# A change to a kernel

A Trainium2 kernel in Tile for eight cores. Each change is traced through the code before it is run; then its result is given, and at the end why.

## The inputs

From the reference program:

~~~python
D_MODEL = 1024
BATCH = 1
SEQ = 512
DEPTH = 2
N_EVEN = (DEPTH + 1) // 2
N_ODD = DEPTH // 2
EPS = 1e-6
S5_WIDTH = D_MODEL // 2
S5_GROUP = 16
S5_GROUPS = S5_WIDTH // S5_GROUP
S5_STATE = 64
DT_MIN = 1e-3
DT_MAX = 1e-1
SWA_HEADS = 8
SWA_HEAD_DIM = 64
SWA_WIDTH = SWA_HEADS * SWA_HEAD_DIM
DILATED_CONFIGS = ((128, 1), (512, 4), (2048, 16))
SWA_BLOCK = 128
ROPE_THETA = 10000.0
EVEN_IN = S5_WIDTH + 3 * SWA_WIDTH
EVEN_MIX = S5_WIDTH + SWA_WIDTH
MLSTM_HEADS = 8
MLSTM_HEAD_DIM = D_MODEL // MLSTM_HEADS
MLSTM_WIDTH = MLSTM_HEADS * MLSTM_HEAD_DIM
MLSTM_CHUNK = 64
CONV_WIDTH = 4
ODD_IN = 4 * MLSTM_WIDTH + 2 * MLSTM_HEADS
MLP_HIDDEN = 4 * D_MODEL
kernel_name = 'hybrid_s5_dilated_swa_mlstm_trunk'
~~~

The reference program's inputs, by name, type and shape, before any split over the cores:

~~~text
x: bfloat16 [1, 512, 1024]
norm_mix_g: bfloat16 [2, 1024]
norm_mlp_g: bfloat16 [2, 1024]
mlp_w1: bfloat16 [2, 1024, 4096]
mlp_w2: bfloat16 [2, 4096, 1024]
ev_w_in: bfloat16 [1, 1024, 2048]
s5_a_re: bfloat16 [1, 32, 64]
s5_a_im: bfloat16 [1, 32, 64]
s5_log_dt: bfloat16 [1, 32]
s5_b_re: bfloat16 [1, 32, 64, 16]
s5_b_im: bfloat16 [1, 32, 64, 16]
s5_c_re: bfloat16 [1, 32, 16, 64]
s5_c_im: bfloat16 [1, 32, 16, 64]
s5_d: bfloat16 [1, 512]
s5_w_glu: bfloat16 [1, 512, 512]
swa_q_g: bfloat16 [1, 64]
swa_k_g: bfloat16 [1, 64]
ev_w_out: bfloat16 [1, 1024, 1024]
od_w_in: bfloat16 [1, 1024, 4112]
od_b_gates: bfloat16 [1, 16]
od_conv_w: bfloat16 [1, 4, 2048]
od_conv_b: bfloat16 [1, 2048]
od_head_g: bfloat16 [1, 1024]
od_w_out: bfloat16 [1, 1024, 1024]
~~~

## The kernel

This version passes the check below.

~~~python
import math
import numpy as np
import ml_dtypes
import concourse.bass as bass
from concourse import mybir
ALL = ("core_a", "core_b", "hbm")
AF = mybir.ActivationFunctionType
OP = mybir.AluOpType
F32 = mybir.dt.float32
BF = mybir.dt.bfloat16
AX = mybir.AxisListType
GROUPS = [list(range(8))]
EPS = 1e-6
TWO_PI = 6.283185
SIN_SET = "silu_and_others"
GELU_SET = "gelu_apprx_tanh_and_others"
XP = ((0, 2), (2, 4), (4, 6), (6, 8))
PIECES = ((0, 3), (3, 5), (5, 7), (7, 8))
NP = len(PIECES)
def input_shard_spec():
    return {
        "mlp_w1": (None, None, ALL),
        "mlp_w2": (None, ALL, None),
        "s5_a_re": (None, ALL, None),
        "s5_a_im": (None, ALL, None),
        "s5_log_dt": (None, ALL),
        "s5_b_re": (None, ALL, None, None),
        "s5_b_im": (None, ALL, None, None),
        "s5_c_re": (None, ALL, None, None),
        "s5_c_im": (None, ALL, None, None),
        "s5_d": (None, ALL),
        "s5_w_glu": (None, None, ALL),
        "od_head_g": (None, ALL),
    }
def _tables():
    ident = np.eye(128)
    p = np.arange(128)[:, None]
    j = np.arange(512)[None, :]
    mult = lambda d: ((d >= 0) & (d <= 128)) * 1.0 + ((d >= 0) & (d % 4 == 0)) * 1.0 + ((d >= 0) & (d % 16 == 0)) * 1.0
    mb = np.where(mult(p - (j - 384)) > 0, 0.0, -1e30)
    f = np.arange(128)[None, :]
    ctr = np.concatenate([mult(128 * (3 - m) + f - p) for m in range(4)], axis=1)
    rot = np.zeros((128, 128))
    for m in range(128):
        if m % 64 < 32:
            rot[m + 32, m] = -1.0
        else:
            rot[m - 32, m] = 1.0
    blk = (np.arange(128)[:, None] // 64 == np.arange(128)[None, :] // 64) / 64.0
    inv = 10000.0 ** (-np.arange(0, 64, 2) / 64.0)
    ang = inv[np.arange(128) % 32][:, None] * np.arange(512)[None, :]
    tb = np.concatenate([ident, rot, blk], axis=1).astype(ml_dtypes.bfloat16)
    tm = np.concatenate([mb, ctr], axis=1).astype(ml_dtypes.bfloat16)
    um = np.where(f < p, 1e30, 0.0)
    idx = np.concatenate([np.arange(9), 8.0 * np.arange(1, 65)])[None, :] * np.ones((128, 1))
    ti = np.concatenate([um, idx], axis=1).astype(np.float32)
    tf = np.concatenate([np.cos(ang), np.sin(ang)], axis=1).astype(np.float32)
    return tb, tm, ti, tf
def kernel(tc, ins, outs):
    nc = tc.nc
    out = outs[0]
    V, S, G, T, SY = nc.vector, nc.scalar, nc.gpsimd, nc.tensor, nc.sync
    tbl_b, tbl_m, tbl_i, tbl_f = _tables()
    tb_d = nc.inline_tensor(tbl_b, name="ktb")
    tm_d = nc.inline_tensor(tbl_m, name="ktm")
    ti_d = nc.inline_tensor(tbl_i, name="kti")
    tf_d = nc.inline_tensor(tbl_f, name="ktf")
    pid = nc.sync.partition_id()
    with tc.sbuf_pool(name="sb", bufs=1) as sb, tc.psum_pool(name="pp", bufs=1) as pp:
        cnt = [0]
        PERS = ("ye",)
        cur = [sb]
        def open_pool(name):
            guard = tc.sbuf_pool(name=name, bufs=1, reuse_waits="tile")
            cur[0] = guard.__enter__()
            return guard
        SHARED = {"xa3": 1, "xa2": 6, "xa1": 1, "snd3": 1, "snd2": 2, "snd1": 1, "rcv3": 1, "rcv2": 2, "rcv1": 1, "xs3": 1, "xs2": 4, "xs1": 1, "xf3": 1, "xf2": 2, "xf1": 1, "yr": 1, "wout": 2, "rl": 2, "h": 4, "tt": 4, "sq": 1, "ln": 1, "r": 4, "xn": 2, "cm": 4, "cmg": 4, "w1_": 1, "w2_": 1}
        def st(shape, dt=F32, nm="t"):
            cnt[0] += 1
            if nm in SHARED:
                return sb.tile(shape, dt, name=f"{nm}{cnt[0]}", tag=nm, bufs=SHARED[nm])
            pool = sb if nm in PERS else cur[0]
            return pool.tile(shape, dt, name=f"{nm}{cnt[0]}")
        def ps(shape=(128, 512), dt=F32, tag="ps", bufs=8):
            cnt[0] += 1
            return pp.tile(list(shape), dt, name=f"ps{cnt[0]}", tag=tag, bufs=bufs)
        ev = open_pool("ev")
        xt = st([128, 4, 1024], BF, "xt")
        tb = sb.tile([128, tbl_b.shape[1]], BF, name="tb")
        for t in range(4):
            SY.dma_start(out=xt[:, t, :], in_=ins["x"][0, t * 128:(t + 1) * 128, :])
            if t == 0:
                SY.dma_start(out=tb[:], in_=tb_d[:, :])
        idt = sb.tile([128, tbl_i.shape[1]], F32, name="idt")
        G.dma_start(out=idt[:], in_=ti_d[:, :])
        prm = st([16, 128], BF, "prm")
        abf = st([128, 2, 2], BF, "abf")
        prm2 = st([29, 128], BF, "prm2")
        flat = lambda n: ins[n][:, :, :].flatten()
        rows = lambda a: a.rearrange("(r p) -> r p", p=128)
        with nc.allow_non_contiguous_dma(reason="small parameter columns"):
            for i, n in enumerate(("s5_a_re", "s5_a_im")):
                S.dma_start(out=abf[:, i, :], in_=flat(n).rearrange("(j p) -> p j", p=128))
        ldt = st([128, 2], BF, "ldt")
        for g in range(2):
            src = ins["s5_log_dt"][0, :].rearrange("(j g) -> g j", g=2)[g:g + 1, :]
            G.dma_start(out=ldt[g * 64:(g + 1) * 64, :], in_=src.broadcast_to([64, 2]))
        G.dma_start(out=prm[0:16, :], in_=rows(ins["norm_mix_g"][:, :].flatten()))
        braw = st([128, 2, 2, 16], BF, "braw")
        craw = st([64, 2, 2, 64], BF, "craw")
        for i, n in enumerate(("re", "im")):
            G.dma_start(out=craw[:, i, 0, :], in_=ins["s5_c_" + n][0, :, :, :].rearrange("g c s -> (g c) s"))
        for i, n in enumerate(("re", "im")):
            G.dma_start(out=braw[:, i], in_=ins["s5_b_" + n][:, :, :, :].flatten().rearrange("(j p c) -> p j c", p=128, c=16))
        G.dma_start(out=prm2[27:28, 0:64], in_=ins["swa_q_g"][0:1, :])
        G.dma_start(out=prm2[27:28, 64:128], in_=ins["swa_k_g"][0:1, :])
        for h in range(2):
            G.dma_start(out=prm2[28:29, h * 64:(h + 1) * 64], in_=ins["s5_d"][0:1, :])
        win = st([128, 8, 256], BF, "win")
        wsrc = ins["ev_w_in"][0, :, :].rearrange("(k p) c -> p k c", p=128)
        for i, b0 in ((2, 0), (3, 1536), (0, 512), (1, 1024)):
            SY.dma_start(out=win[:, :, i * 64:(i + 1) * 64], in_=wsrc[:, :, bass.ds(pid * 64 + b0, 64)])
        SY.dma_start(out=prm2[0:16, :], in_=rows(ins["norm_mlp_g"][:, :].flatten()))
        SY.dma_start(out=prm2[16:17, :], in_=ins["od_head_g"][0:1, :])
        for i in range(2):
            SY.dma_start(out=prm2[17 + 5 * i:21 + 5 * i, :], in_=ins["od_conv_w"][0, :, bass.ds(pid * 128 + 1024 * i, 128)])
            SY.dma_start(out=prm2[21 + 5 * i:22 + 5 * i, :], in_=ins["od_conv_b"][0:1, bass.ds(pid * 128 + 1024 * i, 128)])
        tf = st([128, tbl_f.shape[1]], F32, "tf")
        SY.dma_start(out=tf[:], in_=tf_d[:, :])
        tm = st([128, tbl_m.shape[1]], BF, "tm")
        SY.dma_start(out=tm[:], in_=tm_d[:, :])
        xo = st([64, 1024], BF, "xo")
        SY.dma_start(out=xo[:], in_=ins["x"][0, bass.ds(pid * 64, 64), :])
        ident, rot0, blk64 = tb[:, 0:128], tb[:, 128:256], tb[:, 256:384]
        maskb, ctr = tm[:, 0:512], tm[:, 512:1024].rearrange("p (m f) -> p m f", m=4)
        cosr, sinr = tf[:, 0:512], tf[:, 512:1024]
        um, idx = idt[:, 0:128], idt[:, 128:201]
        DEP = mybir.DependencyInfo(mybir.DependencyClass.Sync, mybir.DependencyReason.DATA)
        chain = []
        def load(o, i, after=None, depth=3):
            d = SY.dma_start(out=o, in_=i)
            if after is not None:
                tc.add_manual_dep(d.ins, after.ins.name, DEP, reason="phase gate")
            if len(chain) >= depth:
                tc.add_manual_dep(d.ins, chain[-depth].ins.name, DEP, reason="few loads in flight")
            chain.append(d)
        def load_wout(w, src, halves, after):
            n = 128 // halves
            for r in range(0, 8, halves):
                for h in range(halves):
                    a = h * 512 + r * n
                    load(w[h * n:(h + 1) * n, r:r + halves, :], src[a:a + n * halves, :].rearrange("(r p) d -> p r d", p=n), after)
        def load_w1(l, after):
            w1 = st([128, 8, 512], BF, "w1_")
            for h in range(4):
                load(w1[:, h * 2:(h + 1) * 2], ins["mlp_w1"][l, h * 256:(h + 1) * 256, :].rearrange("(k p) f -> p k f", p=128), after)
            return w1
        def load_w2(l, after):
            w2 = st([128, 4, 1024], BF, "w2_")
            for h in range(4):
                load(w2[:, h], ins["mlp_w2"][l, h * 128:(h + 1) * 128, :], after)
            return w2
        prT = sb.tile([128, 20], F32, name="prT")
        pr2 = sb.tile([128, 29], F32, name="pr2")
        gbf = sb.tile([128, 4, 8], BF, name="gbf")
        ones = sb.tile([128, 128], BF, name="ones")
        V.memset(ones[:], 1.0)
        onesm = sb.tile([128, 128], BF, name="onesm")
        V.memset(onesm[:], 1.0 / 128.0)
        epsb = sb.tile([128, 1], F32, name="epsb")
        V.memset(epsb[:], EPS)
        lneps = sb.tile([128, 1], F32, name="lneps")
        V.memset(lneps[:], math.log(EPS))
        on32 = sb.tile([128, 128], F32, name="on32")
        V.memset(on32[:], 1.0)
        MAN = {mybir.EngineType.PE, mybir.EngineType.Activation, mybir.EngineType.DVE}
        def coll(o, i, **kw):
            with tc.collective(replica_groups=GROUPS, shared_outs=[o], sems=1) as cc:
                (recv,) = cc.sems
                inc = cc.remote_dma_broadcast_einops(o, i, remote_sem=recv, **kw)
                cc.wait_inc(recv, inc, acquire=[o])
        def fold_gain(E, w, g, a=0, b=8):
            for k in range(a, b):
                E.tensor_scalar(out=w[:, k], in0=w[:, k], scalar1=g[:, k:k + 1], scalar2=None, op0=OP.mult)
        NOSYNC = mybir.DependencyInfo(mybir.DependencyClass.NoSync, mybir.DependencyReason.DATA)
        def table(after, name="natural_log_exp_and_others"):
            t = nc.scalar.preload_act_table_set(name)
            if after is not None:
                tc.add_manual_dep(t.ins, after.ins.name, NOSYNC, reason="table order")
            return t
        sq_box = []
        def rms(xT, power):
            sq = st([128, 8, 64], BF, "sq")
            sq_box.append(sq)
            S.activation(out=sq[:], in_=xT[:], func=AF.Square)
            p = ps((128, 64))
            for k in range(8):
                T.matmul(p[:], ones[:], sq[:, k, :], start=(k == 0), stop=(k == 7))
            ln = st([128, 64], F32, "ln")
            S.activation(out=ln[:], in_=p[:], func=AF.Ln, scale=1.0 / 1024, bias=epsb[:])
            r = st([128, 64], F32, "r")
            S.activation(out=r[:], in_=ln[:], func=AF.Exp, scale=power)
            return r
        def warm(n):
            p = ps()
            for _ in range(n):
                T.matmul(p[:, 0:384], ident, tb[:], start=True, stop=True)
        def bcast(cc, sem, o, i, **kw):
            return cc.remote_dma_broadcast_einops(o, i, remote_sem=sem, **kw)
        def xa_set(pieces):
            return [st([128, 8, b - a, 64], BF, f"xa{b - a}") for a, b in pieces]
        def block(outs_, sems):
            return tc.collective(replica_groups=GROUPS, shared_outs=outs_, sems=sems)
        PAT_X = dict(repeat="R p b f -> S p R b f")
        PAT_Y = dict(rearrange="R p S f -> S p R f")
        def rhs(xa, k, pieces=XP):
            for i, (a, b) in enumerate(pieces):
                if a <= k < b:
                    return xa[i][:, :, k - a, :]
        def v8(p):
            return p.rearrange("p (r f) -> p r f", r=8)
        xbd = st([128, 2, 2, 8, 64], BF, "xbd")
        clb = st([128, 2, 2, 9, 64], BF, "clb")
        V.memset(xbd[:], 0.0)
        V.memset(clb[:], 0.0)
        va = st([128, 4, 128], BF, "va")
        V.memset(va[:, :, 0:64], 1.0)
        wglu = sb.tile([128, 8, 64], BF, name="wglu")
        V.memset(wglu[64:128], 0.0)
        dd = st([128, 64], BF, "dd")
        V.memset(dd[:], 0.0)
        xaT = st([128, 4, 8, 128], BF, "xaT")
        def cmul(E, orr, oi, a_r, a_i, b_r, b_i, shape, neg_im=False):
            t = [st(shape, F32, "cmg" if E is G else "cm") for _ in range(4)]
            E.tensor_mul(t[0][:], a_r, b_r)
            E.tensor_mul(t[1][:], a_i, b_i)
            E.tensor_sub(orr, t[0][:], t[1][:])
            E.tensor_mul(t[2][:], a_r, b_i)
            E.tensor_mul(t[3][:], a_i, b_r)
            if neg_im:
                E.tensor_add(t[2][:], t[2][:], t[3][:])
                E.tensor_scalar(out=oi, in0=t[2][:], scalar1=-1.0, scalar2=0.0, op0=OP.mult, op1=OP.add)
            else:
                E.tensor_add(oi, t[2][:], t[3][:])
        def x_transpose(t):
            p = ps((128, 8, 128), BF)
            for k in range(8):
                T.transpose(p[:, k, :], xt[:, t, k * 128:(k + 1) * 128], ident)
            return p
        def x_evac(t, p):
            V.tensor_copy(out=xaT[:, t], in_=p[:])
        def gram(t):
            for k in range(8):
                T.matmul(gr[:, t, :], xaT[:, t, k, :], xaT[:, t, k, :], start=(k == 0), stop=(k == 7))
        manual = tc.manual_schedule(engines=MAN)
        manual.__enter__()
        table(None)
        pw0 = ps()
        for _ in range(14):
            T.matmul(pw0[:, 0:128], ones[:], ones[:], start=True, stop=True)
        gr = ps((128, 4, 128))
        p0 = x_transpose(0)
        a32 = st([128, 3, 2], F32, "a32")
        V.tensor_copy(out=a32[:, 2, :], in_=ldt[:])
        V.tensor_copy(out=a32[:, 0:2, :], in_=abf[:])
        dt = st([128, 2], F32, "dt")
        S.activation(out=dt[:], in_=a32[:, 2, :], func=AF.Exp)
        gmix = [prT[:, 4:12], prT[:, 12:20]]
        gbf0 = gbf[:, 0, :]
        p1 = x_transpose(1)
        pprm1 = ps((128, 64), BF)
        T.transpose(pprm1[:, 0:16], prm[:], ident[0:16, 0:16])
        p2 = x_transpose(2)
        k0, k1, k2, kr, ki = (st([128, 2], F32, "kk") for _ in range(5))
        x_evac(0, p0)
        ar = st([128, 2], F32, "ar")
        V.tensor_mul(ar[:], a32[:, 0, :], dt[:])
        th = st([128, 2], F32, "th")
        V.scalar_tensor_tensor(out=th[:], in0=a32[:, 1, :], scalar=1.0 / (2 * math.pi), in1=dt[:], op0=OP.mult, op1=OP.mult)
        ex = st([128, 2, 9], F32, "ex")
        for j in range(2):
            S.activation(out=ex[:, j, :], in_=idx[:, 0:9], func=AF.Exp, scale=ar[:, j:j + 1])
        table(None, SIN_SET)
        ph = st([128, 2, 2, 73], F32, "ph")
        for j in range(2):
            V.tensor_scalar(out=ph[:, 0, j, :], in0=idx, scalar1=th[:, j:j + 1], scalar2=None, op0=OP.mult)
        V.tensor_scalar(out=ph[:, 1], in0=ph[:, 0], scalar1=0.25, scalar2=None, op0=OP.add)
        rd = st([128, 2, 2, 73], F32, "rd")
        MAGIC = 12582912.0
        V.tensor_scalar(out=rd[:], in0=ph[:], scalar1=MAGIC, scalar2=MAGIC, op0=OP.add, op1=OP.subtract)
        V.tensor_sub(ph[:], ph[:], rd[:])
        sc = st([128, 2, 2, 73], F32, "sc")
        S.activation(out=sc[:], in_=ph[:], func=AF.Sin, scale=TWO_PI)
        V.tensor_copy(out=prT[:, 4:20], in_=pprm1[:, 0:16])
        V.tensor_copy(out=gbf0, in_=gmix[0])
        x_evac(1, p1)
        p3 = x_transpose(3)
        x_evac(2, p2)
        V.tensor_mul(k0[:], a32[:, 0, :], a32[:, 0, :])
        V.tensor_mul(k1[:], a32[:, 1, :], a32[:, 1, :])
        V.tensor_add(k0[:], k0[:], k1[:])
        V.reciprocal(out=k2[:], in_=k0[:])
        S.activation(out=xaT[:, 3], in_=p3[:], func=AF.Copy)
        G.tensor_copy(out=craw[:, :, 1, :], in_=craw[:, :, 0, :])
        wuv = win[:, :, 128:256]
        for h in range(2):
            G.tensor_tensor(out=wuv[:, 4 * h:4 * h + 4], in0=win[:, 4 * h:4 * h + 4, 128:256], in1=gbf0[:, 4 * h:4 * h + 4].unsqueeze(2).broadcast_to([128, 4, 128]), op=OP.mult)
        gram(0)
        gram(1)
        pc = ps((128, 2, 64), BF)
        for i in range(2):
            T.transpose(pc[:, i, :], craw[:, i].rearrange("p a b -> p (a b)"), ident[0:64, 0:64])
        cc32 = st([128, 2, 2, 16], F32, "cc32")
        for g in range(2):
            S.activation(out=cc32[g * 64:(g + 1) * 64], in_=pc[g * 64:(g + 1) * 64].rearrange("p i (j g c) -> p i j g c", j=2, g=2)[:, :, :, g, :], func=AF.Copy)
        whi = st([128, 8, 128], BF, "whi")
        table(None)
        lp = st([128, 2, 2, 9], F32, "lp")
        V.tensor_mul(lp[:, 0], ex[:], sc[:, 1, :, 0:9])
        V.tensor_mul(lp[:, 1], ex[:], sc[:, 0, :, 0:9])
        gram(2)
        gram(3)
        rho = st([128, 2, 2, 64], F32, "rho")
        rotc, rots = sc[:, 1, :, 9:73], sc[:, 0, :, 9:73]
        lpb = lambda i, a, b: lp[:, i, :, a:b].unsqueeze(3).broadcast_to([128, 2, b - a, 16])
        bbb = lambda i, n: i.unsqueeze(2).broadcast_to([128, 2, n, 16])
        clc = st([128, 2, 2, 9, 16], BF, "clc")
        cmul(G, clc[:, 0], clc[:, 1], lpb(0, 0, 9), lpb(1, 0, 9), bbb(cc32[:, 0], 9), bbb(cc32[:, 1], 9), [128, 2, 9, 16], neg_im=True)
        lr1 = st([128, 2], F32, "lr1")
        V.tensor_scalar(out=lr1[:], in0=lp[:, 0, :, 1], scalar1=-1.0, scalar2=None, op0=OP.add)
        li = lp[:, 1, :, 1]
        k3, k4 = st([128, 2], F32, "k3"), st([128, 2], F32, "k4")
        V.tensor_mul(k1[:], li, a32[:, 1, :])
        V.tensor_mul(k3[:], li, a32[:, 0, :])
        V.tensor_mul(k0[:], lr1[:], a32[:, 0, :])
        V.tensor_mul(k4[:], lr1[:], a32[:, 1, :])
        V.tensor_add(kr[:], k0[:], k1[:])
        V.tensor_sub(ki[:], k3[:], k4[:])
        V.tensor_mul(kr[:], kr[:], k2[:])
        V.tensor_mul(ki[:], ki[:], k2[:])
        gm = cur[0].tile([128, 4, 128], F32, name="gm", tag="f2", bufs=2)
        V.tensor_tensor(out=gm[:], in0=gr[:], in1=ident.unsqueeze(1).broadcast_to([128, 4, 128]), op=OP.mult)
        bb = st([128, 2, 2, 16], F32, "bb")
        bc2 = lambda a: a.unsqueeze(2).broadcast_to([128, 2, 16])
        b32 = st([128, 2, 2, 16], F32, "b32")
        V.tensor_copy(out=b32[:], in_=braw[:])
        cmul(V, bb[:, 0], bb[:, 1], bc2(kr[:]), bc2(ki[:]), b32[:, 0], b32[:, 1], [128, 2, 16])
        for k in (6, 7):
            V.tensor_scalar(out=whi[:, k], in0=win[:, k, 0:128], scalar1=gmix[0][:, k:k + 1], scalar2=None, op0=OP.mult)
        xc = st([128, 2, 2, 8, 16], BF, "xc")
        cmul(V, xc[:, 0], xc[:, 1], lpb(0, 0, 8), lpb(1, 0, 8), bbb(bb[:, 0], 8), bbb(bb[:, 1], 8), [128, 2, 8, 16])
        for g in range(2):
            h = slice(g * 64, (g + 1) * 64)
            for j in range(2):
                c0 = (2 * j + g) * 16
                V.tensor_copy(out=xbd[h, :, j, :, c0:c0 + 16], in_=xc[h, :, j])
                clb_i = G.tensor_copy(out=clb[h, :, j, :, c0:c0 + 16], in_=clc[h, :, j])
        for k in range(5):
            S.activation(out=whi[:, k], in_=win[:, k, 0:128], func=AF.Copy, scale=gmix[0][:, k:k + 1])
        v4 = lambda p: p.rearrange("p (t f) -> p t f", t=4)
        pu = ps()
        for k in range(4):
            m0 = T.matmul(v4(pu[:]), wuv[:, k, :], xaT[:, :, k, :], start=(k == 0), stop=False)
        prb = ps()
        T.matmul(prb[:], on32[:], gm[:].rearrange("p t f -> p (t f)"), start=True, stop=True)
        rb0t = st([128, 512], F32, "rb0t")
        S.activation(out=rb0t[:], in_=prb[:], func=AF.Ln, scale=1.0 / 1024, bias=epsb[:])
        S.activation(out=rb0t[:], in_=rb0t[:], func=AF.Exp, scale=-0.5)
        rb0 = rb0t[:]
        S.activation(out=whi[:, 5], in_=win[:, 5, 0:128], func=AF.Copy, scale=gmix[0][:, 5:6])
        for k in range(4, 8):
            T.matmul(v4(pu[:]), wuv[:, k, :], xaT[:, :, k, :], start=False, stop=(k == 7))
        def make_wlo(E, a, b):
            for k in range(a, b):
                E.scalar_tensor_tensor(out=wlo[:, k], in0=win[:, k, 0:128], scalar=gmix[0][:, k:k + 1], in1=whi[:, k], op0=OP.mult, op1=OP.subtract)
        wst = st([64, 2, 2, 8, 128], BF, "wst")
        uv = st([128, 512], BF, "uv")
        wlo = st([128, 8, 128], BF, "wlo")
        pk = ps()
        pq = ps()
        for k in range(8):
            T.matmul(v4(pq[:]), whi[:, k, :], xaT[:, :, k, :], start=(k == 0), stop=False)
        pws = {}
        V.tensor_mul(uv[:], pu[:], rb0)
        for n, (i, j) in enumerate(((0, 0), (1, 0), (0, 1), (1, 1))):
            pws[i, j] = ps((64, 8, 128), BF)
            for l in range(8):
                T.transpose(pws[i, j][:, l, :], xbd[:, i, j, 7 - l, :], ident)
            if n % 2 == 0:
                V.tensor_copy(out=wst[:, i, j], in_=pws[i, j][:])
            else:
                S.activation(out=wst[:, i, j], in_=pws[i, j][:], func=AF.Copy)
        make_wlo(V, 0, 4)
        wl32 = cur[0].tile([128, 4, 128], F32, name="wl32", tag="f2", bufs=2)
        G.tensor_tensor(out=wl32[:], in0=win[:, 4:8, 0:128], in1=gmix[0][:, 4:8].unsqueeze(2).broadcast_to([128, 4, 128]), op=OP.mult)
        G.tensor_tensor(out=wlo[:, 4:8], in0=wl32[:], in1=whi[:, 4:8], op=OP.subtract)
        load(wglu[0:64], ins["s5_w_glu"][0, :, :].rearrange("(r p) c -> p r c", p=64), m0)
        wout_e = st([128, 8, 1024], BF, "wout")
        load_wout(wout_e, ins["ev_w_out"][0, :, :], 2, m0)
        w1_0 = load_w1(0, m0)
        w2_0 = load_w2(0, m0)
        pprm2 = ps((128, 64), BF)
        T.transpose(pprm2[:, 0:29], prm2[:], ident[0:29, 0:29])
        V.tensor_copy(out=pr2[:], in_=pprm2[:, 0:29])
        gmlp = [pr2[:, 0:8], pr2[:, 8:16]]
        for i in range(2):
            z = G.tensor_copy(out=rho[:, i], in_=ex[:, :, 8:9].broadcast_to([128, 2, 64]))
            tc.add_manual_dep(z.ins, clb_i.ins.name, NOSYNC, reason="after the S5 constants")
        G.memset(rho[:, :, :, 0:1], 0.0)
        V.tensor_scalar(out=dd[0:64, :], in0=ident[0:64, 0:64], scalar1=pr2[0:64, 28:29], scalar2=None, op0=OP.mult)
        g32 = st([128, 1], F32, "g32")
        V.tensor_copy(out=g32[64:128, :], in_=pr2[64:128, 27:28])
        V.tensor_scalar(out=g32[0:64, :], in0=pr2[0:64, 27:28], scalar1=0.125, scalar2=None, op0=OP.mult)
        cosg = cosr
        rotg = st([128, 128], F32, "rotg")
        z = G.tensor_scalar(out=rotg[:], in0=rot0, scalar1=g32[:], scalar2=None, op0=OP.mult)
        rotg_i = G.tensor_scalar(out=cosg, in0=cosr, scalar1=g32[:], scalar2=None, op0=OP.mult)
        tc.add_manual_dep(rotg_i.ins, z.ins.name, NOSYNC, reason="rotation first")
        qT = st([128, 512], F32, "qT")
        kT = st([128, 512], F32, "kT")
        yall = st([128, 8, 512], BF, "wout")
        for t in (qT, kT):
            z = G.memset(t[64:128, :], 0.0)
            tc.add_manual_dep(z.ins, clb_i.ins.name, NOSYNC, reason="after the S5 constants")
        yz = G.memset(yall[64:128], 0.0)
        tc.add_manual_dep(yz.ins, rotg_i.ins.name, NOSYNC, reason="after the rotation weights")
        u3 = uv[:].rearrange("p (c l) -> p c l", l=8)
        pvs = ps((128, 2, 2, 64))
        for i in range(2):
            for j in range(2):
                for l in range(8):
                    T.matmul(pvs[:, i, j, :], wst[:, i, j, l, :], u3[0:64, :, l], start=(l == 0), stop=(l == 7))
        for k in range(8):
            T.matmul(v4(pq[:]), wlo[:, k, :], xaT[:, :, k, :], start=False, stop=(k == 7))
        for lag in range(8):
            o = pk[0:64, lag * 64:(lag + 1) * 64]
            n = 0
            for i in range(2):
                for j in range(2):
                    n += 1
                    T.matmul(o, xbd[:, i, j, lag, :], clb[:, i, j, 0, :], start=(n == 1), stop=(n == 4 and lag > 0))
            if lag == 0:
                T.matmul(o, dd[:], ident[:, 0:64], start=False, stop=True)
        rc = rotc.unsqueeze(1).broadcast_to([128, 2, 2, 64])
        rsn = rots.unsqueeze(1).broadcast_to([128, 2, 2, 64])
        ma, mb_, vm, zz = (st([128, 2, 2, 64], F32, "s5t") for _ in range(4))
        V.tensor_mul(ma[:], pvs[:], rc)
        V.tensor_mul(mb_[:], pvs[:], rsn)
        V.tensor_add(vm[:, 0], ma[:, 0], mb_[:, 1])
        V.tensor_sub(vm[:, 1], ma[:, 1], mb_[:, 0])
        fl = lambda a: a.rearrange("p i j c -> p (i j c)")
        V.tensor_tensor_scan(out=fl(zz[:]), data0=fl(rho[:]), data1=fl(vm[:]), initial=0.0, op0=OP.mult, op1=OP.add)
        qk = st([128, 512], F32, "qk")
        V.tensor_mul(qk[:], pq[:], rb0)
        qsq = st([128, 512], BF, "qsq")
        S.activation(out=qsq[:], in_=qk[:], func=AF.Square)
        kall = st([64, 8, 64], BF, "kall")
        S.activation(out=kall[:], in_=pk[0:64].rearrange("p (l c) -> p l c", l=8), func=AF.Copy)
        na, nb = ma, mb_
        V.tensor_mul(na[:], zz[:], rc)
        V.tensor_mul(nb[:], zz[:], rsn)
        ss = st([128, 2, 2, 64], BF, "ss")
        V.tensor_sub(ss[:, 0], na[:, 0], nb[:, 1])
        V.tensor_add(ss[:, 1], na[:, 1], nb[:, 0])
        pv = ps((128, 4, 128), BF)
        pr = ps()
        T.matmul(pr[:], rotg[:], qk[:], start=True, stop=True)
        pm = ps()
        T.matmul(pm[:], blk64, qsq[:], start=True, stop=True)
        lnq = cur[0].tile([128, 512], F32, name="lnq", tag="f2", bufs=2)
        S.activation(out=lnq[:], in_=pm[:], func=AF.Ln, bias=epsb[:])
        rsq = lnq
        S.activation(out=rsq[:], in_=lnq[:], func=AF.Exp, scale=-0.5)
        for t in range(4):
            T.transpose(pv[:, t, :], uv[:, t * 128:(t + 1) * 128], ident)
        S.activation(out=va[:, :, 64:128], in_=pv[:, :, 64:128], func=AF.Copy)
        t1 = st([128, 512], F32, "t1")
        V.tensor_mul(t1[:], qk[:], cosg)
        py = ps()
        py3 = py[0:64, :].rearrange("p (c l) -> p c l", l=8)
        for lag in range(8):
            T.matmul(py3[:, :, lag:8], kall[:, lag, :], u3[0:64, :, 0:8 - lag], start=(lag == 0), stop=False, skip_group_check=True)
        n = 0
        for l in range(8):
            for i in range(2):
                for j in range(2):
                    n += 1
                    T.matmul(py3[:, 1:64, l], clb[:, i, j, l + 1, :], ss[:, i, j, 0:63], start=False, stop=(n == 32), skip_group_check=True)
        t2 = cur[0].tile([128, 512], F32, name="t2", tag="f2", bufs=2)
        for a in (0, 256):
            c = slice(a, a + 256)
            V.tensor_mul(t2[:, c], pr[:, c], sinr[:, c])
            V.tensor_add(t1[:, c], t1[:, c], t2[:, c])
            V.tensor_mul(qT[0:64, c], t1[0:64, c], rsq[0:64, c])
            V.tensor_mul(kT[0:64, c], t1[64:128, c], rsq[64:128, c])
        ya = st([64, 512], BF, "ya")
        table(None, GELU_SET)
        S.activation(out=ya[:], in_=py[0:64, :], func=AF.Gelu_apprx_tanh)
        table(None)
        negm = st([128, 4], F32, "negm")
        pes, pscs = [], []
        def scores(q):
            kn = (q + 1) * 128
            psc = ps()
            T.matmul(psc[:, 0:kn], qT[:, q * 128:kn], kT[:, 0:kn], start=True, stop=False)
            T.matmul(psc[:, 0:kn], ident, maskb[:, 384 - 128 * q:512], start=False, stop=True)
            V.tensor_reduce(out=negm[:, q:q + 1], in_=psc[:, 0:kn], axis=AX.X, op=OP.max, negate=True)
            pe = st([128, 4, 128], BF, "pe")
            S.activation(out=pe[:, 0:q + 1, :].rearrange("p a b -> p (a b)"), in_=psc[:, 0:kn], func=AF.Exp, bias=negm[:, q:q + 1])
            pes.append(pe)
        pTs = {}
        def turn(q):
            ppt = ps((128, 4, 128), BF)
            for k in range(q + 1):
                T.transpose(ppt[:, k, :], pes[q][:, k, :], ident)
            pTs[q] = cur[0].tile([128, 4, 128], BF, name=f"pT{q}", tag="pT", bufs=3)
            V.tensor_mul(pTs[q][:, 0:q + 1, :], ppt[:, 0:q + 1, :], ctr[:, 3 - q:4, :])
        def weigh(q):
            for k in range(q + 1):
                T.matmul(po[:, q * 128:(q + 1) * 128], va[:, k, :], pTs[q][:, k, :], start=(k == 0), stop=(k == q))
        def glu(a, b):
            for r in range(a, b):
                T.matmul(pz[0:64, :], wglu[:, r, :], yall[:, r, :], start=(r == 0), stop=(r == 7))
        ye = st([128, 512], BF, "ye")
        rcd = cur[0].tile([128, 512], F32, name="rcd", tag="f2", bufs=2)
        def normalize(a, b):
            S.activation(out=rcd[0:64, a:b], in_=po[0:64, a:b], func=AF.Ln)
            S.activation(out=rcd[64:128, a:b], in_=rcd[0:64, a:b], func=AF.Exp, scale=-1.0)
            V.tensor_mul(ye[64:128, a:b], po[64:128, a:b], rcd[64:128, a:b])
        scores(0)
        scores(1)
        yr = st([128, 8, 64], BF, "yr")
        xa1 = xa_set(XP)
        blk_a = block([yall[0:64], yr[:]] + [x[:] for x in xa1], 2 + NP)
        cc = blk_a.__enter__()
        n = bcast(cc, cc.sems[0], yall[0:64], ya[:], repeat="R p f -> S p R f")
        cc.wait_inc(cc.sems[0], n, acquire=[yall[0:64]])
        po = ps()
        scores(2)
        scores(3)
        turn(0)
        turn(1)
        pz = ps()
        glu(0, 4)
        weigh(0)
        weigh(1)
        glu(4, 8)
        normalize(0, 256)
        tz = cur[0].tile([64, 512], F32, name="tz", tag="f2", bufs=2)
        V.tensor_scalar(out=tz[:], in0=pz[0:64, :], scalar1=-43.0, scalar2=None, op0=OP.max)
        turn(2)
        turn(3)
        S.activation(out=tz[:], in_=tz[:], func=AF.Exp, scale=-1.0)
        S.activation(out=tz[:], in_=tz[:], func=AF.Ln, bias=1.0)
        tb16 = cur[0].tile([64, 512], BF, name="tb16", tag="pT", bufs=3)
        S.activation(out=tb16[:], in_=tz[:], func=AF.Exp, scale=-1.0)
        fold_gain(V, w1_0, gmlp[0], 0, 4)
        pt0 = ps((128, 8, 64), BF)
        for k in range(4):
            T.transpose(pt0[:, k, :], xo[:, k * 128:(k + 1) * 128], ident[0:64, 0:64])
        weigh(2)
        weigh(3)
        for k in range(4, 8):
            T.transpose(pt0[:, k, :], xo[:, k * 128:(k + 1) * 128], ident[0:64, 0:64])
        V.tensor_mul(ye[0:64, :], tb16[:], ya[:])
        normalize(256, 512)
        x0T = sb.tile([128, 8, 64], F32, name="x0T")
        warm(9)
        V.tensor_copy(out=x0T[:], in_=pt0[:])
        fold_gain(V, w1_0, gmlp[0], 4, 8)
        manual.__exit__(None, None, None)
        def out_proj(cc, sems, y, yr, w, xT, xa, keep=None):
            n = bcast(cc, sems[0], yr[:], y[:].rearrange("p (s f) -> p s f", s=8), **PAT_Y)
            cc.wait_inc(sems[0], n, acquire=[yr[:]])
            xn = st([128, 8, 64], F32, "xn")
            inc = []
            for i, (a, b) in enumerate(XP):
                p = ps((128, b - a, 64))
                for d in range(a, b):
                    for r in range(8):
                        T.matmul(p[:, d - a, :], w[:, r, d * 128:(d + 1) * 128], yr[:, r, :], start=(r == 0), stop=(r == 7))
                xs = st([128, b - a, 64], BF, f"xs{b - a}")
                V.tensor_add(xs[:], p[:], xT[:, a:b, :])
                if keep is not None:
                    keep.append(xs)
                if i >= 2:
                    cc.wait_inc(sems[i - 1], inc[i - 2], acquire=[xa[i - 2][:]])
                inc.append(bcast(cc, sems[1 + i], xa[i][:], xs[:], **PAT_X))
                V.tensor_add(xn[:, a:b, :], p[:], xT[:, a:b, :])
            for i in (NP - 2, NP - 1):
                cc.wait_inc(sems[1 + i], inc[i], acquire=[xa[i][:]])
            return xn
        def mlp(xa, w1, w2, rcvs, cc, hook, before_last, mid, between, tail):
            sems = cc.sems
            pz = [ps() for _ in range(4)]
            for a, b in XP[:-1]:
                for k in range(a, b):
                    for m in range(4):
                        mm = T.matmul(v8(pz[m][:]), w1[:, k, m * 128:(m + 1) * 128], rhs(xa, k), start=(k == 0), stop=False)
                        if k + m == 0 and hook:
                            hook(mm)
            before_last()
            hs = []
            for m in range(4):
                for k in range(*XP[-1]):
                    T.matmul(v8(pz[m][:]), w1[:, k, m * 128:(m + 1) * 128], rhs(xa, k), start=False, stop=(k == 7))
                rl = st([128, 512], F32, "rl")
                S.activation(out=rl[:], in_=pz[m][:], func=AF.Relu)
                h = st([128, 512], BF, "h")
                V.tensor_mul(h[:], pz[m][:], rl[:])
                hs.append(h)
            def w2_piece(i):
                a, b = PIECES[i]
                snd = st([128, 8, b - a, 64], BF, f"snd{b - a}")
                pb = [ps() for _ in range(a, b)]
                if i == 0:
                    for m in range(4):
                        for d in range(a, b):
                            T.matmul(pb[d - a][:], w2[:, m, d * 128:(d + 1) * 128], hs[m][:], start=(m == 0), stop=(m == 3))
                for d in range(a, b):
                    if i > 0:
                        for m in range(4):
                            T.matmul(pb[d - a][:], w2[:, m, d * 128:(d + 1) * 128], hs[m][:], start=(m == 0), stop=(m == 3))
                    if d in (0, 2, 4, 6, 7):
                        S.activation(out=snd[:, :, d - a, :], in_=v8(pb[d - a][:]), func=AF.Copy)
                    else:
                        V.tensor_copy(out=snd[:, :, d - a, :], in_=v8(pb[d - a][:]))
                    between(d)
                return bcast(cc, sems[i], rcvs[i][:], snd[:], rearrange="R p S b f -> S p R b f")
            n = [w2_piece(0)]
            mid()
            n.append(w2_piece(1))
            for i in range(2, NP):
                cc.wait_inc(sems[i - 2], n[i - 2], acquire=[rcvs[i - 2][:]])
                n.append(w2_piece(i))
            tail(n)
        def rcv_set():
            return [st([128, 8, b - a, 64], BF, f"rcv{b - a}") for a, b in PIECES]
        manual = tc.manual_schedule(engines=MAN)
        manual.__enter__()
        x1T = out_proj(cc, cc.sems[1:2 + NP], ye, yr, wout_e, x0T, xa1)
        blk_a.__exit__(None, None, None)
        ev.__exit__(None, None, None)
        cur[0] = sb
        od = open_pool("od")
        owin = st([128, 8, 4, 128], BF, "owin")
        wg = st([128, 8, 2], BF, "wg")
        bg = st([128, 1], BF, "bg")
        def load_odd(mm):
            osrc = ins["od_w_in"][0, :, :].rearrange("(k p) c -> p k c", p=128)
            with nc.allow_non_contiguous_dma(reason="gate columns"):
                for i in range(2):
                    load(wg[:, :, i:i + 1], osrc[:, :, bass.ds(pid + 4096 + 8 * i, 1)], mm)
                    load(bg[i * 64:(i + 1) * 64, 0:1], ins["od_b_gates"][0:1, bass.ds(pid + 8 * i, 1)].broadcast_to([64, 1]))
            for h in range(2):
                for i in range(4):
                    load(owin[:, h * 4:(h + 1) * 4, i, :], osrc[:, h * 4:(h + 1) * 4, bass.ds(pid * 128 + i * 1024, 128)])
        wgr = st([128, 8, 2, 64], BF, "wgr")
        cdg = st([128, 2, 4, 128], BF, "cdg")
        cb = [pr2[:, 21:22], pr2[:, 26:27]]
        bg32 = st([128, 1], F32, "bg32")
        r1_box = []
        def stat1():
            r1_box.append(rms(x1T, -1.0))
        def odd_constants():
            wgf = st([128, 8, 2], F32, "wgf")
            G.tensor_tensor(out=wgf[:], in0=wg[:], in1=gmix[1].unsqueeze(2).broadcast_to([128, 8, 2]), op=OP.mult)
            G.tensor_copy(out=wgr[:], in_=wgf[:].unsqueeze(3).broadcast_to([128, 8, 2, 64]))
            G.tensor_copy(out=bg32[:], in_=bg[:, 0:1])
            for i in range(2):
                for j in range(4):
                    G.tensor_scalar(out=cdg[:, i, j, :], in0=ident, scalar1=pr2[:, 17 + 5 * i + j:18 + 5 * i + j], scalar2=None, op0=OP.mult)
        xa2 = xa_set(PIECES)
        rbc = st([128, 8, 64], F32, "rbc")
        rcv0 = rcv_set()
        blk_b = block([o[:] for o in rcv0] + [x[:] for x in xa2] + [rbc[:]], 2 * NP + 1)
        cc = blk_b.__enter__()
        x2T = st([128, 8, 64], F32, "xn")
        incx = []
        wg2 = wgr[:].rearrange("p k i c -> p k (i c)")
        ws = [wg2, owin[:, :, 0], owin[:, :, 1], owin[:, :, 2], owin[:, :, 3]]
        pj = []
        def inproj(m, a, b):
            for k in range(a, b):
                mm = T.matmul(v8(pj[m][:]), ws[m][:, k, :], rhs(xa2, k, PIECES), start=(k == 0), stop=(k == 7))
            return mm
        red = {}
        sq2 = st([128, 8, 64], BF, "sq")
        def reduce_mm(rcv, i):
            a, b = PIECES[i]
            red[i] = ps((128, b - a, 64))
            for r in range(8):
                T.matmul(red[i][:], ident, rcv[i][:, r], start=(r == 0), stop=(r == 7))
        def scale_add(i, r1, xT, o):
            a, b = PIECES[i]
            t = st([128, b - a, 64], F32, "tt")
            V.tensor_mul(t[:], red[i][:], r1[:].unsqueeze(1).broadcast_to([128, b - a, 64]))
            V.tensor_add(o[:], t[:], xT[:, a:b, :])
            return t
        def keep_x2(i, t):
            a, b = PIECES[i]
            V.tensor_add(x2T[:, a:b, :], t[:], x1T[:, a:b, :])
            S.activation(out=sq2[:, a:b, :], in_=x2T[:, a:b, :], func=AF.Square)
        nx = []
        def send_x2(i):
            a, b = PIECES[i]
            xs = st([128, b - a, 64], BF, f"xs{b - a}")
            t = scale_add(i, r1_box[0], x1T, xs)
            nx.append(bcast(cc, cc.sems[NP + i], xa2[i][:], xs[:], **PAT_X))
            return t
        def got_x2(i):
            cc.wait_inc(cc.sems[NP + i], nx[i], acquire=[xa2[i][:]])
        ts = []
        def between_0(d):
            if d == 5:
                reduce_mm(rcv0, 0)
            if d == 6:
                ts.append(send_x2(0))
        def rcv_last(rcvs, i, n):
            cc.wait_inc(cc.sems[i], n[i], acquire=[rcvs[i][:]])
        def tail_x2(n):
            pj.extend(ps() for _ in range(3))
            reduce_mm(rcv0, 1)
            ts.append(send_x2(1))
            rcv_last(rcv0, 2, n)
            reduce_mm(rcv0, 2)
            ts.append(send_x2(2))
            for i in range(3):
                keep_x2(i, ts[i])
            got_x2(0)
            inproj(0, 0, 3)
            rcv_last(rcv0, 3, n)
            reduce_mm(rcv0, 3)
            a, b = PIECES[3]
            t = st([128, b - a, 64], F32, "tt")
            V.tensor_mul(t[:], red[3][:], r1_box[0][:].unsqueeze(1).broadcast_to([128, b - a, 64]))
            keep_x2(3, t)
            xs = st([128, b - a, 64], BF, "xs1")
            V.tensor_add(xs[:], t[:], x1T[:, a:b, :])
            nx.append(bcast(cc, cc.sems[NP + 3], xa2[3][:], xs[:], **PAT_X))
            pr2s = ps((128, 64))
            for k in range(8):
                T.matmul(pr2s[:], ones[:], sq2[:, k, :], start=(k == 0), stop=(k == 7))
            inproj(1, 0, 3)
            ln = st([128, 64], F32, "ln")
            S.activation(out=ln[:], in_=pr2s[:], func=AF.Ln, scale=1.0 / 1024, bias=epsb[:])
            r2 = st([128, 64], F32, "r")
            S.activation(out=r2[:], in_=ln[:], func=AF.Exp, scale=-0.5)
            got_x2(1)
            inproj(0, 3, 5)
            got_x2(2)
            inproj(0, 5, 7)
            nr = bcast(cc, cc.sems[2 * NP], rbc[:], r2[:], repeat="R p f -> S p R f")
            got_x2(3)
            inproj(0, 7, 8)
            inproj(1, 3, 8)
            tail_box.append(inproj(2, 0, 8))
            cc.wait_inc(cc.sems[2 * NP], nr, acquire=[rbc[:]])
            pj.extend(ps() for _ in range(2))
            pj.extend(ps() for _ in range(2))
        def fold_owin(a, b):
            for k in range(a, b):
                V.tensor_scalar(out=owin[:, k], in0=owin[:, k], scalar1=gmix[1][:, k:k + 1], scalar2=None, op0=OP.mult)
        def before_last_0():
            stat1()
            odd_constants()
        def mid_0():
            fold_owin(0, 8)
        tail_box = []
        mlp(xa1, w1_0, w2_0, rcv0, cc, load_odd, before_last_0, mid_0, between_0, tail_x2)
        blk_b.__exit__(None, None, None)
        rb2 = rbc[:].rearrange("p r f -> p (r f)")
        mo = tail_box[0]
        wout_o = st([128, 8, 1024], BF, "wout")
        load_wout(wout_o, ins["od_w_out"][0, :, :], 1, mo)
        w1_1 = load_w1(1, mo)
        w2_1 = load_w2(1, mo)
        gt = st([128, 512], F32, "gt")
        V.tensor_mul(gt[:], pj[0][:], rb2)
        fa = st([64, 512], F32, "fa")
        S.activation(out=fa[:], in_=gt[64:128, :], func=AF.Abs, bias=bg32[64:128, :])
        S.activation(out=fa[:], in_=fa[:], func=AF.Exp, scale=-1.0)
        S.activation(out=fa[:], in_=fa[:], func=AF.Ln, bias=1.0)
        fm = st([64, 512], F32, "fm")
        V.tensor_scalar(out=fm[:], in0=gt[64:128, :], scalar1=bg32[64:128, :], scalar2=0.0, op0=OP.add, op1=OP.min)
        qps = []
        def qk_scale(i):
            qp = st([128, 515], BF, "qp")
            V.memset(qp[:, 0:3], 0.0)
            V.tensor_mul(qp[:, 3:515], pj[1 + i][:], rb2)
            qps.append(qp)
        def qk_conv(i):
            p = ps()
            for j in range(4):
                T.matmul(p[:], cdg[:, i, j, :], qps[i][:, j:j + 512], start=(j == 0), stop=(j == 3))
            o = st([128, 512], BF, "qko")
            S.activation(out=o[:], in_=p[:], func=AF.Silu, bias=cb[i])
            return o
        qk_scale(0)
        qk_scale(1)
        table(None, SIN_SET)
        qT_ = qk_conv(0)
        kT_ = qk_conv(1)
        table(None)
        inproj(3, 0, 8)
        qkT = [qT_, kT_]
        Fc = st([64, 512], F32, "Fc")
        V.tensor_tensor_scan(out=Fc[:], data0=fm[:], data1=fa[:], initial=0.0, op0=OP.add, op1=OP.subtract)
        ig = st([64, 512], F32, "ig")
        V.scalar_tensor_tensor(out=ig[:], in0=gt[0:64, :], scalar=bg32[0:64, :], in1=Fc[:], op0=OP.add, op1=OP.subtract)
        Mx = st([128, 512], F32, "Mx")
        V.tensor_tensor_scan(out=Mx[0:64], data0=ig[:], data1=ig[:], initial=0.0, op0=OP.max, op1=OP.max)
        pac = ps((128, 4))
        for s in range(4):
            T.matmul(pac[:, s:s + 1], ig[0:1, s * 128:(s + 1) * 128], on32[0:1, 0:1], start=True, stop=True)
        S.activation(out=Mx[64:128], in_=Mx[0:64], func=AF.Copy)
        vt = st([128, 512], BF, "vt")
        V.tensor_mul(vt[:], pj[3][:], rb2)
        acol = st([128, 4], F32, "acol")
        V.tensor_scalar(out=acol[:], in0=pac[:], scalar1=-0.5 * math.log(128.0), scalar2=None, op0=OP.add)
        Md = st([128, 4, 128], F32, "Md")
        V.tensor_tensor(out=Md[:], in0=Mx[:].rearrange("p (a b) -> p a b", a=4), in1=um.unsqueeze(1).broadcast_to([128, 4, 128]), op=OP.add)
        pss = []
        for s in range(4):
            w = 512 - 128 * s
            pss.append(ps())
            T.matmul(pss[s][:, 0:w], qkT[1][:, s * 128:(s + 1) * 128], qkT[0][:, s * 128:512], start=True, stop=True)
        pv2 = ps((128, 4, 128), BF)
        for t in range(4):
            T.transpose(pv2[:, t, :], vt[:, t * 128:(t + 1) * 128], ident)
        inproj(4, 0, 8)
        v2 = st([128, 4, 128], BF, "v2")
        V.tensor_copy(out=v2[:], in_=pv2[:])
        fmx = st([128, 512], F32, "fmx")
        G.tensor_tensor(out=fmx[0:64], in0=Fc[:], in1=Mx[0:64], op=OP.add)
        G.tensor_copy(out=fmx[64:128], in_=fmx[0:64])
        Dt = [st([128, 512], BF, "Dt") for _ in range(4)]
        for s in range(4):
            if s < 3:
                S.activation(out=Dt[s][:, 128:512 - 128 * s], in_=Mx[:, 128 * (s + 1):512], func=AF.Exp, scale=-1.0, bias=acol[:, s:s + 1])
            S.activation(out=Dt[s][:, 0:128], in_=Md[:, s, :], func=AF.Exp, scale=-1.0, bias=acol[:, s:s + 1])
        pn, pd = ps(), ps()
        pts = []
        for s in range(4):
            w = 512 - 128 * s
            t = st([128, 512], BF, "P")
            V.tensor_mul(t[:, 0:w], pss[s][:, 0:w], Dt[s][:, 0:w])
            pts.append(t)
        em = st([128, 512], F32, "em")
        S.activation(out=em[:], in_=fmx[:], func=AF.Exp, scale=-2.0, bias=lneps[:])
        og = st([128, 512], F32, "og")
        V.tensor_mul(og[:], pj[4][:], rb2)
        V.tensor_scalar(out=og[:], in0=og[:], scalar1=-43.0, scalar2=None, op0=OP.max)
        ddn = st([128, 512], F32, "ddn")
        nsq = st([128, 512], BF, "nsq")
        tot = st([128, 512], F32, "tot")
        pms = ps()
        for s in range(4):
            w = 512 - 128 * s
            T.matmul(pd[:, s * 128:512], ones[:], pts[s][:, 0:w], start=(s == 0), stop=(s == 3), skip_group_check=True)
        for s in range(4):
            w = 512 - 128 * s
            T.matmul(pn[:, s * 128:512], v2[:, s, :], pts[s][:, 0:w], start=(s == 0), stop=(s == 3), skip_group_check=True)
        y2 = st([128, 512], BF, "ye")
        HV = (slice(0, 256), slice(256, 512))
        for c in HV:
            S.activation(out=ddn[:, c], in_=pd[:, c], func=AF.Square, scale=1e-3)
            V.scalar_tensor_tensor(out=ddn[:, c], in0=em[:, c], scalar=2.8e17, in1=ddn[:, c], op0=OP.min, op1=OP.max)
        for c in HV:
            S.activation(out=nsq[:, c], in_=pn[:, c], func=AF.Square)
            T.matmul(pms[:, c], onesm[:], nsq[:, c], start=True, stop=True)
        S.activation(out=og[:], in_=og[:], func=AF.Exp, scale=-1.0)
        S.activation(out=og[:], in_=og[:], func=AF.Ln, bias=1.0)
        for c in HV:
            V.tensor_add(tot[:, c], pms[:, c], ddn[:, c])
            S.activation(out=tot[:, c], in_=tot[:, c], func=AF.Ln)
        for c in HV:
            V.scalar_tensor_tensor(out=og[:, c], in0=tot[:, c], scalar=0.5, in1=og[:, c], op0=OP.mult, op1=OP.add)
            S.activation(out=og[:, c], in_=og[:, c], func=AF.Exp, scale=-1.0)
        for c in HV:
            V.scalar_tensor_tensor(out=y2[:, c], in0=pn[:, c], scalar=pr2[:, 16:17], in1=og[:, c], op0=OP.mult, op1=OP.mult)
        warm(18)
        fold_gain(V, w1_1, gmlp[1])
        od.__exit__(None, None, None)
        cur[0] = sb
        yr2 = st([128, 8, 64], BF, "yr")
        xa3 = xa_set(XP)
        with block([yr2[:]] + [x[:] for x in xa3], 1 + NP) as cc:
            xs3 = []
            x3T = out_proj(cc, cc.sems, y2, yr2, wout_o, x2T, xa3, xs3)
        fin = open_pool("fin")
        xgp = [st([64, 8, (b - a) * 128], BF, "xg")[:] for a, b in PIECES]
        rcv1 = rcv_set()
        blk_d = block([o[:] for o in rcv1] + xgp, 2 * NP)
        cc = blk_d.__enter__()
        r3_box = []
        rc3 = st([64, 1], F32, "rc3")
        x3lo = st([128, 1, 64], BF, "x3lo")
        x3k = st([64, 1, 128], F32, "x3k")
        def stat3():
            r3_box.append(rms(x3T, -1.0))
            p = ps((64, 1))
            for k in range(8):
                T.matmul(p[:], sq_box[-1][:, k, :], ones[:, 0:1], start=(k == 0), stop=(k == 7))
            S.activation(out=rc3[:], in_=p[:], func=AF.Ln, scale=1.0 / 1024, bias=epsb[0:64, :])
            S.activation(out=rc3[:], in_=rc3[:], func=AF.Exp, scale=-1.0)
            V.tensor_sub(x3lo[:], x3T[:, 7:8, :], xs3[3][:, 1:2, :])
        def last_rows():
            p = ps((64, 1, 128))
            T.matmul(p[:, 0, :], xs3[3][:, 1, :], ident, start=True, stop=False)
            T.matmul(p[:, 0, :], x3lo[:, 0, :], ident, start=False, stop=True)
            S.activation(out=x3k[:], in_=p[:], func=AF.Copy)
        sends = []
        def go(i):
            return bcast(cc, cc.sems[NP + i], xgp[i], sends[i][:].rearrange("p a b -> p (a b)"), repeat="R p f -> S p R f")
        def done(i, n):
            cc.wait_inc(cc.sems[NP + i], n, acquire=[xgp[i]])
        xsl = {}
        def rows_sum(i):
            a, b = PIECES[i]
            xsl[i] = st([128, b - a, 64], BF, f"xs{b - a}")
            scale_add(i, r3_box[0], x3T, xsl[i])
        def rows_out(i):
            a, b = PIECES[i]
            p = ps((64, b - a, 128), BF)
            for d in range(b - a):
                T.transpose(p[:, d, :], xsl[i][:, d, :], ident)
            xf = st([64, b - a, 128], BF, f"xf{b - a}")
            c = S.activation(out=xf[:], in_=p[:], func=AF.Copy)
            sends.append(xf)
            copies.append(c)
        no = []
        copies = []
        def between_1(d):
            if d == 5:
                reduce_mm(rcv1, 0)
                rows_sum(0)
            if d == 6:
                last_rows()
                rows_out(0)
            if d == 7:
                no.append(go(0))
        def tail_out(n):
            reduce_mm(rcv1, 1)
            rcv_last(rcv1, 2, n)
            rows_sum(1)
            reduce_mm(rcv1, 2)
            rows_sum(2)
            warm(3)
            rows_out(1)
            no.append(go(1))
            rcv_last(rcv1, 3, n)
            rows_out(2)
            no.append(go(2))
            p = ps((64, 1, 128))
            for d in range(1):
                for r in range(8):
                    T.matmul(p[:, d, :], rcv1[3][:, r, d, :], ident, start=(r == 0), stop=(r == 7))
            xf = st([64, 1, 128], BF, "xf1")
            V.scalar_tensor_tensor(out=xf[:], in0=p[:], scalar=rc3[:], in1=x3k[:], op0=OP.mult, op1=OP.add)
            sends.append(xf)
            done(0, no[0])
            no.append(go(3))
            for i in range(1, NP):
                done(i, no[i])
        mlp(xa3, w1_1, w2_1, rcv1, cc, None, stat3, lambda: None, between_1, tail_out)
        blk_d.__exit__(None, None, None)
        manual.__exit__(None, None, None)
        for i, (a, b) in enumerate(PIECES):
            d = (SY, S)[i % 2].dma_start(out=out[0, :, a * 128:b * 128].rearrange("(r f) d -> f r d", f=64), in_=xgp[i])
            if i == 0:
                tc.add_manual_dep(d.ins, copies[2].ins.name, DEP, reason="behind the last all-gathers")
        fin.__exit__(None, None, None)
~~~

## The check

Each version is built for the chip and then run in the instruction-level simulator with its race detector on. The run must end, and the outputs must be finite and agree with the reference within bounds. A version can fail by a data race, a semaphore race, a deadlock, NaN or inf, wrong values, a read of memory that it has not written, or a refusal by the build. The simulator fills memory that was never written with NaN and refuses most reads of bytes that still belong to an earlier tile. Tile gives a tile its slot at its first write; tiles of one tag take their slots in the order in which the code first writes them, while other ready work may be reordered; a deadlock over slots is found when the kernel is built.

## Change 1, to the kernel above

~~~diff
--- before.py
+++ after.py
@@ -473,7 +473,6 @@
         S.activation(out=rsq[:], in_=lnq[:], func=AF.Exp, scale=-0.5)
         for t in range(4):
             T.transpose(pv[:, t, :], uv[:, t * 128:(t + 1) * 128], ident)
-        S.activation(out=va[:, :, 64:128], in_=pv[:, :, 64:128], func=AF.Copy)
         t1 = st([128, 512], F32, "t1")
         V.tensor_mul(t1[:], qk[:], cosg)
         py = ps()
@@ -523,12 +522,15 @@
                 T.matmul(pz[0:64, :], wglu[:, r, :], yall[:, r, :], start=(r == 0), stop=(r == 7))
         ye = st([128, 512], BF, "ye")
         rcd = cur[0].tile([128, 512], F32, name="rcd", tag="f2", bufs=2)
-        def normalize(a, b):
+        def nln(a, b):
             S.activation(out=rcd[0:64, a:b], in_=po[0:64, a:b], func=AF.Ln)
+        def nexp(a, b):
             S.activation(out=rcd[64:128, a:b], in_=rcd[0:64, a:b], func=AF.Exp, scale=-1.0)
+        def nmul(a, b):
             V.tensor_mul(ye[64:128, a:b], po[64:128, a:b], rcd[64:128, a:b])
         scores(0)
         scores(1)
+        S.activation(out=va[:, :, 64:128], in_=pv[:, :, 64:128], func=AF.Copy)
         yr = st([128, 8, 64], BF, "yr")
         xa1 = xa_set(XP)
         blk_a = block([yall[0:64], yr[:]] + [x[:] for x in xa1], 2 + NP)
@@ -541,19 +543,17 @@
         turn(0)
         turn(1)
         pz = ps()
-        glu(0, 4)
+        glu(0, 8)
         weigh(0)
         weigh(1)
-        glu(4, 8)
-        normalize(0, 256)
         tz = cur[0].tile([64, 512], F32, name="tz", tag="f2", bufs=2)
         V.tensor_scalar(out=tz[:], in0=pz[0:64, :], scalar1=-43.0, scalar2=None, op0=OP.max)
         turn(2)
         turn(3)
         S.activation(out=tz[:], in_=tz[:], func=AF.Exp, scale=-1.0)
+        nln(0, 256)
         S.activation(out=tz[:], in_=tz[:], func=AF.Ln, bias=1.0)
-        tb16 = cur[0].tile([64, 512], BF, name="tb16", tag="pT", bufs=3)
-        S.activation(out=tb16[:], in_=tz[:], func=AF.Exp, scale=-1.0)
+        nexp(0, 256)
         fold_gain(V, w1_0, gmlp[0], 0, 4)
         pt0 = ps((128, 8, 64), BF)
         for k in range(4):
@@ -562,8 +562,13 @@
         weigh(3)
         for k in range(4, 8):
             T.transpose(pt0[:, k, :], xo[:, k * 128:(k + 1) * 128], ident[0:64, 0:64])
+        nln(256, 512)
+        tb16 = cur[0].tile([64, 512], BF, name="tb16", tag="pT", bufs=3)
+        S.activation(out=tb16[:], in_=tz[:], func=AF.Exp, scale=-1.0)
+        nexp(256, 512)
+        nmul(0, 256)
         V.tensor_mul(ye[0:64, :], tb16[:], ya[:])
-        normalize(256, 512)
+        nmul(256, 512)
         x0T = sb.tile([128, 8, 64], F32, name="x0T")
         warm(9)
         V.tensor_copy(out=x0T[:], in_=pt0[:])
~~~

### Trace

1. Hunks in diff order.
 - Hunk 1 removes the ScalarE copy `va[:, :, 64:128]` from `pv`, after the four transposes.
 - Hunk 2 splits `normalize` into `nln`, `nexp`, `nmul` (buffers `po`, `rcd`, `ye`). It also puts the `va` copy after `scores(1)`.
 - Hunk 3 merges `glu(0, 4)` and `glu(4, 8)` into `glu(0, 8)` before `weigh(0)`, drops `normalize(0, 256)`, places `nln(0, 256)` between the two in-place `tz` activations, puts `nexp(0, 256)` after them, and moves `tb16` out (tags `f2`, `pT`).
 - Hunk 4 puts `nln(256, 512)`, `tb16`, `nexp(256, 512)`, `nmul(0, 256)`, the lower `ye` product and `nmul(256, 512)` after `weigh(3)`.

2. Does any reader of `va` come before the moved copy? The only reader is `T.matmul(po[...], va[:, k, :], pTs[q][:, k, :], ...)` in `weigh`. The first call, `weigh(0)`, stands after `glu(0, 8)`, well after the copy. `va[:, :, 0:64]` is still set by the memset of 1.0. Every byte is written first, and Tile adds the wait from PE on ScalarE.

3. Does `pv` living longer starve the eight `ps` slots? First writes from there on run: pv, py, psc0, psc1, psc2, psc3, ppt0, ppt1, pz, po, ppt2, ppt3, pt0, warm. If slots rotate, pz takes the place of pv. Its first write is `glu(0, 8)`, and pv is released by the copy, which needs only the four transposes and the two earlier exponentials on ScalarE. Those need psc0 and psc1, which PE wrote long before pz.
 At psc1 the tiles possibly live are pq, pvs, pk, pr, pm, pv, py, psc0. Of these pq went with `qk`, pvs with `ma` and `mb_`, pk with `kall`, and pm with `lnq`; each of those readers is earlier on its queue than anything that waits on psc1. pr goes with the `t2` products, on VectorE ahead of the first reduce, and those products need `rsq`, `sinr` and `qk` only. No wait runs back to psc1, so no cycle forms.

4. Tag `f2`, two slots. Before: gm, wl32, lnq, t2, rcd, tz. Now `tz` is first written (`V.tensor_scalar(out=tz[:], ...)`) before `nln(0, 256)` first writes `rcd`, although `rcd` was declared earlier. A tile gets its slot at first write, so tz now takes its slot before rcd. The last reader of lnq is `V.tensor_mul(kT[0:64, c], t1[64:128, c], rsq[64:128, c])` with c = 256..511; the last reader of t2 is the `t1` add in the same trip. Both are on VectorE before the `scores` reduces. The two slots are therefore free, and neither tile waits on the other.

5. Tag `pT`, three slots: pT0, pT1, pT2, pT3, tb16. pT3 needs pT0 released by `weigh(0)`, which PE runs before the transposes of `turn(2)`. tb16 needs the next release, from `weigh(1)` (k = 0 and 1), also earlier on PE. Even if tb16 waited for pT2, `weigh(2)` stands ahead of it and depends on nothing that follows tb16. A [64, 512] bf16 tile takes 1024 bytes per partition, the same as [128, 4, 128] bf16.

6. Could the queues block in a ring? PE: scores 2 and 3, turn 0 and 1, glu, weigh 0 and 1, turn 2 and 3, pt0 first half, weigh 2 and 3, pt0 second half, warm. ScalarE: exp 0, exp 1, va, exp 2, exp 3, tz Exp, `nln(0, 256)`, tz Ln, `nexp(0, 256)`, `nln(256, 512)`, tb16, `nexp(256, 512)`. VectorE: reduces, turns 0 and 1, tz max, turns 2 and 3, fold, the three ye products, x0T.
 tz max waits for glu, which waits for the received `yall[0:64]`. `ya` is sent from its gelu before this. `nln(0, 256)` waits for `weigh(1)`; `weigh(2)` waits for turn 2 on VectorE, which needs only ppt2 and a pT slot. `nln(256, 512)` waits for `weigh(3)`. All these edges point backwards in the code.

7. Do engines meet in the `po` bank? `nln(0, 256)` reads `po[0:64, 0:256]` and `weigh(2)` writes the same bank at columns 256..383. The matmul comes later in the code, so Tile's bank-level tracking holds it until the ScalarE read is done. `nmul(0, 256)` now reads columns 0..255 of partitions 64..127 after `weigh(3)`, so it is ordered behind PE. It may be near `nln(256, 512)`, which reads partitions 0..63. The Trainium skill's PSUM page says collisions are per bank and 32-partition quadrant, and those quadrants differ; Tile orders the pair besides.

8. Are the numbers in `po` still intact at the late read? `weigh(2)` starts with `start=True`, which by the PSUM page clears has_written bits over the bank but not data. Groups 0 and 1 are closed, their columns are not written again, and groups 2 and 3 use columns 256..383 and 384..511. In `glu(0, 8)`, `start=(r == 0)` and `stop=(r == 7)` form one group in pz; po is another bank. The sums stand.

9. Values of `rcd` and `tz`. `nln` writes `rcd[0:64, a:b]`, `nexp` reads that and writes `rcd[64:128, a:b]`, `nmul` reads the latter with the same a and b. Both halves are called in that order. tz goes max, Exp, Ln, then tb16 = Exp(-tz); the interleaved calls do not touch tz. `ye[0:64, :]` and both column halves of `ye[64:128]` are written before `out_proj` sends `y[:]`. The clamp at -43 still precedes the exponential.

10. Operands and semaphores. `nmul` has one PSUM input and one SBUF input on VectorE, the rest are ScalarE activations of Ln, Exp and Copy; the Exp and Ln set is reloaded by `table(None)` after the gelu, and Copy is in every set. No wait_inc, send or semaphore index changes. `po` is released by `nmul(256, 512)`, ahead of the out_proj tiles, whose matmuls need `yr`, itself built from the finished `ye`.

11. Weighing: no fault was followed through to an end. The riskiest new access is the swapped slot order of `tz` and `rcd`, closed by allocation at first write and by the VectorE readers of `lnq` and `t2` lying earlier. Next is the late `po` read, closed by disjoint columns and tracked dependencies. The forecast is a pass.

Verdict before the run: it passes the check (chance of passing: 91 in 100).

### Result

The version passed the check.

## Why change 1 passed

A near version read memory that it had not written, or went out of bounds:

~~~text
concourse.bass_interp.WorkerFailure: Worker process crashed during simulation: 1 (exit code 1), 2 (exit code 1), 3 (exit code 1), 4 (exit code 1), 5 (exit code 1), 6 (exit code 1), 7 (exit code 1), 8 (exit code 1)
Worker 1 raised RuntimeError: Attempt to read data for psum tensor ps108_683 (id: 25) accessed memory that's potentially conflicting with
- ps18_192 (line 86, id: 2)
(The other workers' errors are in this exception's `raised`, and on stderr.)
~~~

From that version to this one:

~~~diff
--- before.py
+++ after.py
@@ -555,8 +555,4 @@
         S.activation(out=tz[:], in_=tz[:], func=AF.Ln, bias=1.0)
         nexp(0, 256)
-        tb16 = cur[0].tile([64, 512], BF, name="tb16", tag="pT", bufs=3)
-        S.activation(out=tb16[:], in_=tz[:], func=AF.Exp, scale=-1.0)
-        nln(256, 512)
-        nexp(256, 512)
         fold_gain(V, w1_0, gmlp[0], 0, 4)
         pt0 = ps((128, 8, 64), BF)
@@ -567,4 +563,8 @@
         for k in range(4, 8):
             T.transpose(pt0[:, k, :], xo[:, k * 128:(k + 1) * 128], ident[0:64, 0:64])
+        nln(256, 512)
+        tb16 = cur[0].tile([64, 512], BF, name="tb16", tag="pT", bufs=3)
+        S.activation(out=tb16[:], in_=tz[:], func=AF.Exp, scale=-1.0)
+        nexp(256, 512)
         nmul(0, 256)
         V.tensor_mul(ye[0:64, :], tb16[:], ya[:])
~~~

The place that could most easily break is `nln(256, 512)`, which reads `po[0:64, 256:512]`. The only writers of those columns are `weigh(2)` (256 to 383) and `weigh(3)` (384 to 511). In this version the call stands after both, so the matmuls are written first in the code and Tile makes the ScalarE read wait for them.

The near version called `nln(256, 512)` after `nexp(0, 256)` and the `tb16` exponential, ahead of `weigh(2)` and `weigh(3)`. At that point `po` held only the columns of `weigh(0)` and `weigh(1)`, 0 to 255. Tile can wait only for a writer that the code has already issued, so nothing held the read back. Columns 256 to 511 still carried what an earlier tile had left in that bank. The message says this: a read of `ps108_683` touched memory possibly conflicting with `ps18_192`. It does not name the variables, but the number after `ps` counts the `st` and `ps` calls: the 108th is `po = ps()` and the 18th is `gr`. Among the lines that differ, `nln(256, 512)` is the only read of PSUM that moves.

The deciding rule, that a tile's bytes must be written before the read, comes from the stated check and the message; the code order matters because Tile can wait only for a writer that the code has already issued. Before the change, `normalize(256, 512)` stood after `weigh(3)`, which gave the same protection.

On a chip. No chip run of this version is shown, and a pass in the simulator leaves that open.

The trace in hindsight. The forecast was right. Step 6 decided it, with "`nln(256, 512)` waits for `weigh(3)`", though as a queue edge and not as a write before a first read; step 11 ranked the `tz` and `rcd` slot order above it.

Step 3 is false in "need `rsq`, `sinr` and `qk` only": `pr` also takes `rotg`, and the `t1` product ahead of them on VectorE takes `cosg`, both made on GpSimd. Step 6 is false in "needs only ppt2 and a pT slot": the multiply also reads `ctr`. Neither adds an edge to later code.

The pass settles, at the build, the slot doubts of steps 4 and 5. The bank point of step 7 rests on Tile's ordering, since the stated check names no bank collision.

To carry over. When a normalisation over column slices of one accumulator is split and moved, check for each slice that the matmuls writing exactly those columns precede its first read in the code. A tile that is partly written protects no other columns.
